# A change to a kernel

A Trainium2 kernel in raw Bass for eight cores. Each change is traced through the code before it is run; then its result is given, and at the end why.

## The inputs

From the reference program:

~~~python
D_MODEL = 2048
BATCH = 8
SEQ = 2048
DEPTH = 1
CHUNK = 64
SUB_CHUNK = 16
N_SUB = CHUNK // SUB_CHUNK
A_HEADS = 8
A_HEAD_DIM = 128
A_WIDTH = A_HEADS * A_HEAD_DIM
B_HEADS = 4
B_KEY_DIM = 128
B_VAL_DIM = 256
B_KEY_WIDTH = B_HEADS * B_KEY_DIM
B_VAL_WIDTH = B_HEADS * B_VAL_DIM
GK_RANK = 16
GATE_LOGIT_NORMALIZER = 16.0
IN_WIDTH = 4 * A_WIDTH + 2 * B_KEY_WIDTH + 2 * B_VAL_WIDTH + GK_RANK + 2 * D_MODEL
FFN_HIDDEN = -(-(8 * D_MODEL) // (3 * 256)) * 256
N_MOD = 6
EPS = 1e-6
kernel_name = "hgrn2_gla_parallel_hybrid_adaln"
def setup_inputs(seed: int = 0) -> dict:
    key = jax.random.key(seed)
    ks = jax.random.split(key, 20)
    D, L = D_MODEL, DEPTH
    def nrm(k, shape, s):
        return jax.random.normal(k, shape, jnp.float32) * s
    return {
        "x": nrm(ks[0], (BATCH, SEQ, D), 1.0),
        "c": nrm(ks[1], (BATCH, D), 1.0),
        "w_ada": nrm(ks[2], (L, D, N_MOD * D), 0.5 * D ** -0.5),
        "b_ada": nrm(ks[3], (L, N_MOD * D), 0.01),
        "norm1_w": 1.0 + nrm(ks[4], (L, D), 0.02),
        "w_in": nrm(ks[5], (L, D, IN_WIDTH), D ** -0.5),
        "w_gk2": nrm(ks[6], (L, GK_RANK, B_KEY_WIDTH), GK_RANK ** -0.5),
        "b_gk2": nrm(ks[7], (L, B_KEY_WIDTH), 0.01),
        "lb_param": nrm(ks[8], (L + 1, A_WIDTH), 0.5),
        "a_norm_w": 1.0 + nrm(ks[9], (L, A_HEAD_DIM), 0.02),
        "b_norm_w": 1.0 + nrm(ks[10], (L, B_VAL_DIM), 0.02),
        "w_up_a": nrm(ks[11], (L, A_WIDTH, D), A_WIDTH ** -0.5),
        "w_up_b": nrm(ks[12], (L, B_VAL_WIDTH, D), B_VAL_WIDTH ** -0.5),
        "w_o": nrm(ks[13], (L, D, D), D ** -0.5),
        "norm2_w": 1.0 + nrm(ks[14], (L, D), 0.02),
        "w_ffn_in": nrm(ks[15], (L, D, 2 * FFN_HIDDEN), D ** -0.5),
        "w_ffn_out": nrm(ks[16], (L, FFN_HIDDEN, D), FFN_HIDDEN ** -0.5),
        "final_norm_w": 1.0 + nrm(ks[17], (D,), 0.02),
    }
~~~

## The kernel

This version passes the check below. Parts that the changes do not touch are left out, as marked.

~~~python
import numpy as np
import concourse.bass as bass
import concourse.mybir as mybir
from concourse.bass_utils import run_bass_kernel_spmd
from contextlib import ExitStack
F32 = mybir.dt.float32
BF16 = mybir.dt.bfloat16
AF = mybir.ActivationFunctionType
ALU = mybir.AluOpType
D = 2048
T = 2048
ST = 1024
NST = T // ST
EPS = 1e-6
KB = 1024
# ... lines 16 to 18 left out
SM_NF = 128
# ... lines 20 to 24 left out
SM_CT = 167
# ... lines 26 to 43 left out
    def tick(self, *names):
        self.n += self.step
        self.events[0] += 1
        for name in names:
            self.now[name] = (self.n, self.events[0])
        return self.handle, self.step
    def at(self, *name):
        value, event = (1, 1) if self.known is None else self.known[name]
        return When(self.handle, value, self.source, event)
class Waits:
    def __init__(self, engine):
        self.engine = engine
        self.past = {}
    def wait_ge(self, when):
        if self.past.get(when.source, 0) < when.event:
            self.past[when.source] = when.event
            self.engine.wait_ge(when.handle, when.value)
class Ring:
# ... lines 62 to 66 left out
        before, self.held[i] = self.held[i], name
        self.place[name] = i
        return before
    def where(self, *name):
        return 0 if self.known is None else self.known[name]
def half(ap, hf):
    return ap[:, hf * 512:hf * 512 + 512]
def build(nc, es, known):
    book = {}
    def din(name, shape):
        return nc.dram_tensor(name, list(shape), F32, kind="ExternalInput").ap()
# ... lines 78 to 88 left out
    w_fo_d = din("w_fo_l", [16, 128, 5632])
    outT = nc.dram_tensor("outT", [16, 128, T], F32, kind="ExternalOutput").ap()
# ... lines 91 to 94 left out
    PB = es.enter_context(nc.psum_tensor("PB", [128, 4096], F32))
# ... lines 96 to 99 left out
    def r1(off, n, dt):
        return view(R1, off, n, dt)
    def r23(off, n, dt, parts=128):
        return view(R23, off, n, dt, parts)
    def cs(off, n, dt, parts=128):
        return view(CS, off, n, dt, parts)
    def psum(i):
        return PB[:, i * 512:i * 512 + 512]
    cm = cs(0, 1024, F32)
    m2 = cs(4096, 512, BF16)
    ident = cs(5120, 128, BF16)
    ones = cs(5376, 128, BF16)
    smalls = cs(5632, NSM, F32)
    mod = cs(6400, 96, F32)
    a1 = cs(6784, 16, F32)
    a2 = cs(6848, 16, F32)
# ... lines 116 to 121 stand in the diff
    nanw = cs(7120, 1, F32)
    wgk2 = cs(7168, 512, F32)
    wgkl = cs(18 * KB, 512, BF16)
    persA = [cs(9728 + h * 512, 128, F32) for h in range(8)]
    persB = [cs(13824 + h * 1024, 256, F32) for h in range(4)]
    m128 = cs(20 * KB, 512, BF16)
    one_f = cs(21 * KB, 1, F32)
    condf = cs(21 * KB + 64, 16, F32)
    def sm(c0, n=1):
        return smalls[:, c0:c0 + n]
    def modc(c0, n=1):
        return mod[:, c0:c0 + n]
    def x_chunk(s, fc):
        return xT[s, fc // 2, :, (fc % 2) * ST:(fc % 2) * ST + ST]
    hT = [r1(kc * 2048, 1024, BF16) for kc in range(16)]
    yT = [r1(32 * KB + c * 2048, 1024, BF16) for c in range(16)]
    xres = [r23(58 * KB + fc * 4096, 1024, F32) if fc < 8 else r1(32 * KB + (fc - 8) * 4096, 1024, F32) for fc in range(16)]
# ... lines 139 to 154 left out
    actT = [r23(32 * KB + j * 2048, 1024, BF16) for j in range(11)]
    sg = r23(54 * KB, 1024, F32)
    sqA = r23(90 * KB, 1024, BF16)
    sqG = [r23(0, 1024, BF16), r23(2 * KB, 1024, BF16)]
    rsG = F5
# ... lines 160 to 191 left out
    def count(name, step=1):
        source = name if step == 16 else name.split("_")[0]
        events = order.setdefault(source, [0])
        c = Count(es.enter_context(nc.semaphore(name)), step, None if known is None else known[name], source, events)
        book[name] = c.now
        return c
    def ring(name, size):
        r = Ring(size, None if known is None else known["ring " + name])
        book["ring " + name] = r.place
        return r
    tile = count("pe_tile")
    turn = count("pe_turn")
    score = count("pe_score")
    state = count("pe_state")
    outp = count("pe_outp")
# ... lines 207 to 212 stand in the diff
    act_norm = count("act_norm")
    act_setup = count("act_setup")
    dve_took = count("dve_took")
    dve_gate = count("dve_gate")
    dve_tail = count("dve_tail")
    dve_norm = count("dve_norm")
    dve_merge = count("dve_merge")
    dve_mod = count("dve_mod")
# ... lines 221 to 226 stand in the diff
    const_pool = [count(f"const_pool{i}", 16) for i in range(4)]
    wring = ring("w", 7)
    bank = ring("bank", 6)
    def took(name):
        return dve_took.at(*name) if known and name in dve_took.known else act_took.at(*name)
    def wplace(name, n, dt=BF16):
        i = wring.where(*name)
        return i, view(WR, i * 4096, n, dt)
    def hT_ready(s, kc):
        return dve_norm.at('hT', s, kc) if s == 0 and kc % 2 else act_norm.at('hT', s, kc)
    START_PLACES = [r1(32 * KB + i * 4 * KB, 2048, BF16) for i in range(8)] + [view(WR, i * 4096, 2048, BF16) for i in range(3, 7)]
    HEAD_PLACES = [r1(at * KB, 2048, BF16) for at in (40, 44, 56)]
    MERGE_PLACES = [r23(at * KB, 2048, BF16) for at in (74, 78, 82, 86)]
    FFN_PLACES = [r1(at * KB, 2048, BF16) for at in (0, 4, 8, 12)]
    def ada_place(u, kp):
        places, first = (START_PLACES, 0) if u < 4 else (HEAD_PLACES, 4) if u < 8 else (MERGE_PLACES, 8) if u < 11 else (FFN_PLACES, 11)
# ... lines 243 to 250 stand in the diff
            return [r23(56 * KB, 512, F32), r23(90 * KB, 512, F32)]
        return [r1(16 * KB, 1024, F32)]
    first_tile = [0]
    for kind, _ in HEADS:
        first_tile.append(first_tile[-1] + (4 if kind == 'A' else 6))
    ADA_TILES = {}
    for u_, at_ in ((4, 1), (5, 10), (6, 20), (7, 28)):
        for kp_ in range(8):
            ADA_TILES.setdefault(min(at_ + kp_, 26) if u_ == 6 else at_ + kp_, []).append((u_, kp_))
    ADA_TURN = {1: 4, 3: 5, 5: 6, 7: 7}
# ... lines 261 to 266 stand in the diff
        on = Waits(pe)
        paired = {}
        banks = [0]
        def weights(name, n):
            i, w = wplace(name, n)
            on.wait_ge(landed[i].at(*name))
            return w
        def free_bank(name):
            i = banks[0] % 4
            banks[0] += 1
            before = bank.put(name, i)
            if before is not None:
                on.wait_ge(took(before))
            return psum(i)
        def pair(name):
            for hf in range(2):
                i = banks[0] % 4
                banks[0] += 1
                before = bank.put((*name, hf), i)
                paired[(*name, hf)] = (i, before)
        def dense_half(name, hf, w, acts, ready=None):
            if (*name, hf) in paired:
                i, before = paired.pop((*name, hf))
                if before is not None:
                    on.wait_ge(took(before))
# ... lines 292 to 295 left out
            for kc in range(nk):
                if ready is not None:
                    on.wait_ge(ready(kc))
                mm = pe.matmul(out, w[:, kc * 128:(kc + 1) * 128], half(acts[kc], hf), start=(kc == 0), stop=(kc == nk - 1))
            mm.then_inc(*tile.tick((*name, hf)))
        def squares_sum(sq, out, name, first, last, c0=0, n=1024):
            for c in range(0, n, 512):
                mm = pe.matmul(out(c0 + c), ones, sq[:, c:c + 512], start=first, stop=last)
            mm.then_inc(*ssq.tick(name))
        def pq(c):
            return psum(4 + c // 512)
        def pr(c):
            return psum(6 + c // 512)
        def ada_turn(u, out):
            on.wait_ge(dve_mod.at('acc', u, 15))
            acc = ada_acc(u)
            n = 1024 // len(acc)
            for m in range(8):
# ... lines 314 to 319 stand in the diff
        def turn_keys(p):
            on.wait_ge(dve_gate.at(p.id, 'kdec', 1))
            on.wait_ge(pt_free[0])
            for b in range(8):
                mm = pe.transpose(pt_bf[:, b * 128:(b + 1) * 128], p.S.kdec[:, b * 128:(b + 1) * 128], ident)
            mm.then_inc(*turn.tick((p.id, 'keys')))
            pt_free[0] = act_tail.at(p.id, 'keys')
        def turn_values(p, ec):
            on.wait_ge(act_took.at(p.s, p.v[ec], 1))
            on.wait_ge(pt_free[0])
            for b in range(8):
                mm = pe.transpose(pt_bf[:, b * 128:(b + 1) * 128], p.S.val[ec][:, b * 128:(b + 1) * 128], ident)
            mm.then_inc(*turn.tick((p.id, 'val', ec)))
            pt_free[0] = act_tail.at(p.id, 'val', ec)
        def scores(p, hf):
            on.wait_ge(p_qs(p, hf))
            on.wait_ge(pa_free[0])
            for j in range(4):
                b = (4 * hf + j) * 128
                mm = pe.matmul(pa[:, j * 128:(j + 1) * 128], p.S.keys[:, b:b + 128], p.S.qs[:, b:b + 128], start=True, stop=True)
            mm.then_inc(*score.tick((p.id, hf)))
            pa_free[0] = dve_tail.at(p.id, 'masked', hf)
        def states(p, hf):
# ... lines 343 to 347 left out
            for ci in range(p.nch):
                c = p.nch * hf + ci
                if p.C == 64:
                    blk, p0, kp, bk, sl = c // 2, 64 * (c % 2), 64, (ps, po)[c % 2], ci // 2
                else:
                    blk, p0, kp, bk, sl = c, 0, 128, (ps, po)[ci // 2], ci % 2
                for ec in range(p.ne):
                    at = sl * p.dv + ec * 128
                    mm = pe.matmul(bk[:, at:at + 128], p.S.kdecT[p0:p0 + kp, blk * 128:(blk + 1) * 128],
                                   p.S.valT[ec][p0:p0 + kp, blk * 128:(blk + 1) * 128], start=True, stop=True)
            mm.then_inc(*state.tick((p.id, hf)))
            st_free[0] = [dve_tail.at(p.id, 'S', hf, p.nch - 1)]
        def outputs(p, hf, ec):
# ... lines 361 to 363 left out
            for jh in range(2):
                on.wait_ge(dve_tail.at(p.id, 'Sbf', hf, jh))
                for j in range(2 * jh, 2 * jh + 2):
# ... lines 367 to 369 left out
                    for cc in range(npc):
                        at = (j * npc + cc) * p.dv + ec * 128
                        c0 = b + cc * p.C
                        mm = pe.matmul(pa[:, j * 128 + cc * p.C:j * 128 + cc * p.C + p.C], S_bf[:, at:at + 128],
                                       p.S.qs[:, c0:c0 + p.C], start=False, stop=(cc == npc - 1))
            mm.then_inc(*outp.tick((p.id, hf, ec)))
            pa_free[0] = act_tail.at(p.id, 'osq', hf, ec)
        def head_sums(p, hf):
# ... lines 378 to 383 left out
            for ec in range(p.ne):
                mm = pe.matmul(nb, ones, p.S.sq[ec], start=(ec == 0), stop=(ec == p.ne - 1))
            mm.then_inc(*hsum.tick((p.id, hf)))
# ... lines 387 to 449 left out
        def head_B(d, p):
            for t in range(12):
                c = (d.v[0], d.v[1], d.k, d.q, d.g[0], d.g[1])[t // 2]
                if t == 2:
                    outs = [free_bank((d.s, 'gate', d.h, hf)) for hf in range(2)]
                    on.wait_ge(act_took.at(d.s, 'gkl'))
                    for hf in range(2):
                        mm = pe.matmul(outs[hf], wgk2[64 * hf:64 * hf + 64, d.h * 128:(d.h + 1) * 128], gkl[64 * hf:64 * hf + 64, :],
                                       start=True, stop=True)
                    mm.then_inc(*tile.tick((d.s, 'gate', d.h, 0), (d.s, 'gate', d.h, 1)))
# ... lines 460 to 493 left out
        pt, pa, ps, po = psum(4), psum(5), psum(6), psum(7)
        pt_bf = PB[:, 2048:2560].bitcast(BF16)
        for s in range(NST):
            if s == 0:
                on.wait_ge(dve_setup.at('ones'))
                for i in range(16):
                    on.wait_ge(act_norm.at('sq', 0, i))
                    squares_sum(sqringA[i % 2], pr, ('in', 0, i), i == 0, i == 15)
                on.wait_ge(act_norm.at('rsA'))
# ... lines 503 to 509 left out
                def low_rank_chunks(u):
                    for kc in range(4 * u, 4 * u + 4):
                        on.wait_ge(hT_ready(0, kc))
                        for hf in range(2):
                            mm = low_rank(0, kc, hf, ps, kc < 2, kc >= 14)
                    if u == 3:
                        mm.then_inc(*tile.tick((0, 'gkl')))
                def tile_chunks(n, u):
                    c = firsts[n]
                    w = weights((0, 'in', c), 2048)
                    for kc in range(4 * u, 4 * u + 4):
                        on.wait_ge(hT_ready(0, kc))
                        for hf in range(2):
# ... lines 523 to 533 stand in the diff
                pa_free = [dve_took.at(0, d.k, 1)]
                st_free = [[act_took.at(0, 'gkl'), dve_took.at('ada', 3)]]
            else:
                pt_free = [act_norm.at('rsG', s - 1)]
                pa_free = [act_norm.at('rsG', s - 1)]
                st_free = [[act_norm.at('rsG', s - 1)]]
            for i in range(NHEAD):
# ... lines 541 to 558 left out
            def sum_D(fc):
                on.wait_ge(act_norm.at('sqD', s, fc))
                squares_sum(sqD[fc % 2], pq, ('D', s, fc), fc == 0, False)
            def sum_D_half(i, hf):
                on.wait_ge(act_norm.at('sqDh', s, i, hf))
# ... lines 564 to 580 left out
            for hf in range(2):
                for i in range(6):
                    c = (i % 2) * 44 + i // 2
                    w = weights((s, 'fi', c), 2048)
                    dense_half((s, 'fi', c), hf, w, h2, (lambda kc: act_norm.at('h2', s, hf, kc)) if i == 0 else None)
                    if hf == 0 and i == 0:
                        sum_D_half(5, 1)
            ahead = [0 if s + 1 < NST else AHEAD]
            def next_input():
                n = ahead[0]
                if n >= AHEAD:
                    return
                ahead[0] += 1
# ... lines 594 to 599 stand in the diff
                    for c in (hc, 44 + hc):
                        w = weights((s, 'fi', c), 2048)
# ... lines 602 to 607 stand in the diff
                        dense_half((s, 'fo', q, fc), hf, w, actT, (lambda j: dve_took.at(s, 'fi', 44 + q * 11 + j, 1)) if fc == 0 else None)
                    if q == 3:
                        if fc > 0:
                            on.wait_ge(act_norm.at('sqG', s, fc - 1))
                            squares_sum(sqG[(fc - 1) % 2], pq, ('G', s, fc - 1), fc == 1, False)
                    elif fc % 2:
                        next_input()
                    if s == 0 and q == 0 and fc == 2:
                        on.wait_ge(act_norm.at('rsD', 0, 0))
                        ada_turn(11, pt)
            if s + 1 < NST:
                out = free_bank((s + 1, 'gkl'))
                free_bank((s + 1, 'gkl', 1))
                for kc in range(16):
                    on.wait_ge(hT_ready(s + 1, kc))
# ... lines 623 to 630 stand in the diff
        def square(x, sq, name):
            act.activation(out=sq, in_=x, func=AF.Square).then_inc(*act_norm.tick(name))
        def root(dst, src, name):
            act.activation(out=dst, in_=src, func=AF.Ln, bias=EPS, scale=1.0 / D).then_inc(*act_norm.tick((*name, 'ln')))
            on.wait_ge(act_norm.at(*name, 'ln'))
# ... lines 636 to 641 stand in the diff
        act.activation(out=omlb, in_=lb, func=AF.Identity, bias=1.0, scale=-1.0).then_inc(*act_setup.tick(('omlb',)))
        on.wait_ge(act_setup.at('omlb'))
        act.activation(out=fsc, in_=omlb, func=AF.Identity, scale=0.5).then_inc(*act_setup.tick(('fsc',)))
        act.activation(out=nanw, in_=sm(SM_ANW), func=AF.Identity, scale=-1.0).then_inc(*act_setup.tick(('nanw',)))
        act.activation(out=nbgk, in_=sm(SM_BGK, 4), func=AF.Identity, scale=-1.0).then_inc(*act_setup.tick(('nbgk',)))
        for i in range(16):
            on.wait_ge(x_landed[i // 2 * 2].at(0))
            if i >= 2:
                on.wait_ge(ssq.at('in', 0, i - 2))
            square(xall[i], sqringA[i % 2], ('sq', 0, i))
        on.wait_ge(ssq.at('in', 0, 15))
        root(rsA, PB[:, 3072:4096], ('rsA',))
        for fc in range(0, 16, 2):
            on.wait_ge(dve_mod.at('a1', fc // 4))
            on.wait_ge(dve_norm.at('xn', 0, fc))
            act.activation(out=hT[fc], in_=xall[fc], func=AF.Identity, bias=modc(fc), scale=a1[:, fc:fc + 1]).then_inc(
                *act_norm.tick(('hT', 0, fc)))
        def low_rank(s):
            on.wait_ge(tile.at(s, 'gkl'))
            i = 6 if s == 0 else bank.where(s, 'gkl')
            act.activation(out=gkl, in_=psum(i), func=AF.Copy).then_inc(*act_took.tick((s, 'gkl'), (s, 'gkl', 1)))
# ... lines 663 to 665 left out
        def take_outputs(p, hf, ec):
            o_ = o_sb[ec if p.ne > 1 else hf]
            on.wait_ge(outp.at(p.id, hf, ec))
            before = fin_before(p, hf)
            if before is not None:
                on.wait_ge(before)
# ... lines 672 to 718 left out
        def take(d, c, hf, dst, func, scale=1.0):
            on.wait_ge(tile.at(d.s, c, hf))
            act.activation(out=half(dst, hf), in_=psum(bank.where(d.s, c, hf)), func=func, scale=scale).then_inc(
# ... lines 722 to 803 left out
        pt, pa, ps, po = psum(4), psum(5), psum(6), psum(7)
        pt_bf = PB[:, 2048:2560].bitcast(BF16)
        for s in range(NST):
# ... lines 807 to 827 left out
            for fc in range(10):
                on.wait_ge(dve_took.at(s, 'o', fc, 1))
                if fc >= 2:
                    on.wait_ge(ssq.at('D', s, fc - 2))
                square(xres[fc], sqD[fc % 2], ('sqD', s, fc))
            def square_half(i, hf):
                on.wait_ge(dve_took.at(s, 'o', 10 + i, hf))
                if hf == 0 and i < 2:
                    on.wait_ge(ssq.at('D', s, 8 + i))
                elif i >= 2:
                    on.wait_ge(ssq.at('Dh', s, i - 2, hf))
                square(half(xres[10 + i], hf), half(sqD[i % 2], hf), ('sqDh', s, i, hf))
            def norm2_root(hf):
                on.wait_ge(ssq.at('Dh', s, 5, hf))
                root(half(rsD, hf), psum(4 + hf), ('rsD', s, hf))
            def norm2_chunk(hf, i):
                on.wait_ge(dve_norm.at('tm', s, hf, i))
                act.activation(out=half(h2[i], hf), in_=tmE[i % 4], func=AF.Identity, bias=modc(48 + i), scale=a2[:, i:i + 1]).then_inc(
                    *act_norm.tick(('h2', s, hf, i)))
            def take_gate(s, j, hf):
                on.wait_ge(tile.at(s, 'fi', j, hf))
                if j > 0:
                    on.wait_ge(dve_took.at(s, 'fi', 44 + j - 1, hf))
                act.activation(out=half(sg, hf), in_=psum(bank.where(s, 'fi', j, hf)), func=AF.Silu).then_inc(
                    *act_took.tick((s, 'fi', j, hf)))
            on.wait_ge(dve_mod.at('a2'))
# ... lines 854 to 875 left out
            def next_input():
# ... lines 877 to 880 left out
                if n < 16:
                    i, xc = wplace((s + 1, 'x', n), 1024, F32)
                    on.wait_ge(landed[i].at(s + 1, 'x', n))
                    if n > 0:
                        on.wait_ge(ssq.at('in', s + 1, n - 1))
                    square(xc, sqA, ('sq', s + 1, n))
                elif n == 16:
                    on.wait_ge(ssq.at('in', s + 1, 15))
                    root(PB[:, 3072:4096], PB[:, 3072:4096], ('rsI', s + 1))
                else:
                    k = n - 17
                    i, xc = wplace((s + 1, 'xx', k), 1024, F32)
                    if k == 0:
                        on.wait_ge(dve_took.at('ada', 11))
                    on.wait_ge(dve_norm.at('xn', s + 1, k))
                    act.activation(out=hT[k], in_=xc, func=AF.Identity, bias=modc(k), scale=a1[:, k:k + 1]).then_inc(
                        *act_norm.tick(('hT', s + 1, k)))
            for q in range(4):
                for j in range(3 if q == 0 else 0, 11):
                    hc = q * 11 + j
                    on.wait_ge(tile.at(s, 'fi', hc, 1))
                    on.wait_ge(dve_took.at(s, 'fi', 44 + hc - 1, 1))
                    i = bank.where(s, 'fi', hc, 0)
# ... lines 904 to 909 stand in the diff
                        if fc >= 2:
                            on.wait_ge(ssq.at('G', s, fc - 2))
                        square(xres[fc], sqG[fc % 2], ('sqG', s, fc))
                    elif fc % 2:
# ... lines 914 to 921 stand in the diff
        dve.memset(ones, 1.0).then_inc(*dve_setup.tick(('ones0',)))
        dve.memset(one_f, 1.0).then_inc(*dve_setup.tick(('ones',)))
        for t_ in persA + persB:
            dve.memset(t_, 0.0).then_inc(*dve_setup.tick(('pers',)))
        on.wait_ge(const_sp[1].at('smalls'))
        dve.tensor_tensor(out=lbt, in0=sm(SM_LB0, 8), in1=sm(SM_LB1, 8), op=ALU.subtract).then_inc(*dve_setup.tick(('lbt',)))
        on.wait_ge(act_setup.at('fsc'))
        dve.tensor_tensor(out=fof, in0=lb, in1=fsc, op=ALU.add).then_inc(*dve_setup.tick(('fof',)))
        on.wait_ge(act_setup.at('nbgk'))
        on.wait_ge(dve_setup.at('fof'))
        def ada_sum(u, kc):
            i, w, _, first = ada_place(u, kc // 2)
            acc = ada_acc(u)
# ... lines 935 to 943 stand in the diff
                on.wait_ge(dve_mod.at('acc', u, kc - 1))
            for x, a_ in enumerate(acc):
                w_ = w[:, kc % 2 * 1024 + x * n:kc % 2 * 1024 + x * n + n]
                if kc == 0:
                    op = dve.tensor_scalar(out=a_, in0=w_, scalar1=condf[:, 0:1], scalar2=None, op0=ALU.mult)
                else:
                    op = dve.scalar_tensor_tensor(out=a_, in0=w_, scalar=condf[:, kc:kc + 1], in1=a_, op0=ALU.mult, op1=ALU.add)
                if x + 1 < len(acc):
# ... lines 952 to 959 stand in the diff
                    *dve_took.tick(('ada', u)))
                on.wait_ge(dve_mod.at('sc1', u))
                dve.scalar_tensor_tensor(out=a1[:, 4 * u:4 * u + 4], in0=modc(16 + 4 * u, 4), scalar=1.0, in1=sm(SM_N1 + 4 * u, 4),
                                         op0=ALU.add, op1=ALU.mult).then_inc(*dve_mod.tick(('a1', u)))
            else:
                c0 = 32 + 8 * (u - 4)
                dve.tensor_tensor(out=modc(c0, 8), in0=src[:, 0:8], in1=sm(SM_BADA + c0, 8), op=ALU.add).then_inc(*dve_took.tick(('ada', u)))
                if u == 9:
                    on.wait_ge(dve_took.at('ada', 9))
                    dve.scalar_tensor_tensor(out=a2, in0=modc(64, 16), scalar=1.0, in1=sm(SM_N2, 16), op0=ALU.add, op1=ALU.mult).then_inc(
                        *dve_mod.tick(('a2',)))
        def first_norm(fc):
            if fc == 0:
                on.wait_ge(act_norm.at('rsA'))
            on.wait_ge(x_landed[fc // 2 * 2].at(0))
# ... lines 975 to 987 stand in the diff
                dve.tensor_scalar(out=hT[fc], in0=xall[fc], scalar1=a1[:, fc:fc + 1], scalar2=modc(fc), op0=ALU.mult, op1=ALU.add).then_inc(
                    *dve_norm.tick(('hT', 0, fc)))
        def masked(p, hf):
            on.wait_ge(score.at(p.id, hf))
            dve.tensor_tensor(out=p.masked[hf], in0=pa, in1=m2 if p.C == 64 else m128, op=ALU.mult).then_inc(
                *dve_tail.tick((p.id, 'masked', hf)))
        def states(p, hf):
# ... lines 995 to 1002 left out
            dve.tensor_copy(out=S(0), in_=p.pers if hf == 0 else S(nch)).then_inc(*dve_tail.tick((p.id, 'S', hf, -1)))
            on.wait_ge(state.at(p.id, hf))
            for ci in range(nch):
# ... lines 1006 to 1011 left out
                dve.scalar_tensor_tensor(out=S(ci + 1), in0=S(ci), scalar=p.S.ebl[:, c:c + 1], in1=bk[:, sl * dv:(sl + 1) * dv],
                                         op0=ALU.mult, op1=ALU.add).then_inc(*dve_tail.tick((p.id, 'S', hf, ci)))
# ... lines 1014 to 1019 left out
        def fin(p, hf):
            on.wait_ge(act_tail.at(p.id, 'rstd', hf))
            for ec in range(p.ne):
                if ec:
                    on.wait_ge(dve_tail.at(p.id, 'y', hf, ec - 1))
                dve.tensor_tensor(out=t_t, in0=o_sb[ec if p.ne > 1 else hf], in1=rstd_t, op=ALU.mult).then_inc(
                    *dve_tail.tick((p.id, 'yn', hf, ec)))
                on.wait_ge(dve_tail.at(p.id, 'yn', hf, ec))
                dve.scalar_tensor_tensor(out=half(p.y[ec], hf), in0=t_t, scalar=p.nw[:, ec:ec + 1], in1=half(p.S.gate[ec], hf),
                                         op0=ALU.mult, op1=ALU.mult).then_inc(*dve_tail.tick((p.id, 'y', hf, ec)))
# ... lines 1030 to 1151 left out
        def add_tile(name, fc, gt):
            on.wait_ge(tile.at(*name, 1))
            i = bank.where(*name, 0)
            dve.scalar_tensor_tensor(out=xres[fc], in0=PB[:, i * 512:i * 512 + 1024], scalar=gt, in1=xres[fc], op0=ALU.mult, op1=ALU.add).then_inc(
                *dve_took.tick((*name, 0), (*name, 1)))
        pt, pa, ps, po = psum(4), psum(5), psum(6), psum(7)
# ... lines 1158 to 1160 left out
        for s in range(NST):
            for i in range(NHEAD):
# ... lines 1163 to 1165 left out
                if s > 0 and i == 1:
                    for fc in range(16):
                        on.wait_ge(stored[fc].at(s - 1))
# ... lines 1169 to 1181 left out
            def add_half(i, hf):
# ... lines 1183 to 1185 left out
                x_ = half(xres[fc], hf)
                dve.scalar_tensor_tensor(out=x_, in0=psum(bank.where(s, 'o', fc, hf)), scalar=modc(32 + fc), in1=x_, op0=ALU.mult, op1=ALU.add).then_inc(
                    *dve_took.tick((s, 'o', fc, hf)))
            def norm2_chunk(hf, i):
                if i == 0:
                    on.wait_ge(act_norm.at('rsD', s, hf))
                if i >= 4:
                    on.wait_ge(act_norm.at('h2', s, hf, i - 4))
                elif hf == 1:
                    on.wait_ge(act_norm.at('h2', s, 0, 12 + i))
                dve.tensor_tensor(out=tmE[i % 4], in0=half(xres[i], hf), in1=half(rsD, hf), op=ALU.mult).then_inc(*dve_norm.tick(('tm', s, hf, i)))
            def act_half(j, hf):
                on.wait_ge(tile.at(s, 'fi', 44 + j, hf))
                on.wait_ge(act_took.at(s, 'fi', j, hf))
                dve.tensor_tensor(out=half(actT[j], hf), in0=psum(bank.where(s, 'fi', 44 + j, hf)), in1=half(sg, hf), op=ALU.mult).then_inc(
# ... lines 1201 to 1218 left out
            ahead = [0 if s + 1 < NST else AHEAD]
            def next_input():
                n = ahead[0]
                if n >= AHEAD:
                    return
                ahead[0] += 1
                if n >= 17:
                    k = n - 17
                    i, xc = wplace((s + 1, 'xx', k), 1024, F32)
                    if k == 0:
# ... lines 1229 to 1234 stand in the diff
                    on.wait_ge(tile.at(s, 'fi', 44 + hc, 1))
                    on.wait_ge(act_took.at(s, 'fi', hc, 1))
                    i = bank.where(s, 'fi', 44 + hc, 0)
                    dve.tensor_tensor(out=actT[j], in0=PB[:, i * 512:i * 512 + 1024], in1=sg, op=ALU.mult).then_inc(
                        *dve_took.tick((s, 'fi', 44 + hc, 0), (s, 'fi', 44 + hc, 1)))
                    if s == 0 and q == 0:
# ... lines 1241 to 1252 stand in the diff
                    *dve_norm.tick(('out', s, fc)))
    def gpsimd_program():
        pool = nc.gpsimd
        on = Waits(pool)
        slot = [0]
        pool.dma_start(out=m2, in_=cst_d[:, 128:640]).then_inc(*const_pool[0].tick(('m2',)))
        pool.dma_start(out=ident, in_=cst_d[:, 0:128]).then_inc(*const_pool[1].tick(('ident',)))
        pool.dma_start(out=wgkl, in_=w_gkl_d[:, :]).then_inc(*const_pool[2].tick(('wgkl',)))
        pool.dma_start(out=m128, in_=cst_d[:, 1664:2176]).then_inc(*const_pool[3].tick(('m128',)))
        def load(name, src, n, dt=BF16):
            i = slot[0] % 7
            slot[0] += 1
            before = wring.put(name, i)
            if before is not None:
                if before[1] == 'x':
                    on.wait_ge(act_norm.at('sq', before[0], before[2]))
                elif before[1] == 'xx':
                    on.wait_ge(act_norm.at('hT', before[0], before[2]))
                elif before[1] == 'in':
                    on.wait_ge(tile.at(before[0], before[2], 1))
                else:
                    on.wait_ge(tile.at(*before, 1))
            pool.dma_start(out=view(WR, i * 4096, n, dt), in_=src).then_inc(*landed[i].tick(name))
# ... lines 1276 to 1285 stand in the diff
                on.wait_ge(tile.at(0, 87, 1))
            pool.dma_start(out=place, in_=w_ada_d[u * 8 + kp]).then_inc(*ada_landed[i].tick((u, kp)))
        def w_in(s, c):
            load((s, 'in', c), w_in_d[c], 2048)
        on.wait_ge(x_landed[14].at(0))
        for u in range(4):
            for kp in range(8):
                ada(u, kp)
            if u == 0:
                d = heads[0][0]
                for c in (d.v[0], d.v[1], d.k):
                    w_in(0, c)
        for s in range(NST):
            for d in heads[s]:
                order = (d.q, d.f, d.v[0], d.g[0]) if d.kind == 'A' else (d.v[0], d.v[1], d.k, d.q, d.g[0], d.g[1])
# ... lines 1301 to 1307 stand in the diff
                            ada(u, kp)
            for fc in range(16):
                w_in(s, 56 + fc)
                w_in(s, 72 + fc)
                if fc:
                    load((s, 'upb', fc - 1), w_upb_d[fc - 1], 1024)
                    load((s, 'upa', fc - 1), w_upa_d[fc - 1], 1024)
                for u, kp in ada_behind(s, fc - 1):
                    ada(u, kp)
# ... lines 1317 to 1332 left out
            for q in range(4):
                for j in range(3 if q == 0 else 0, 11):
                    hc = q * 11 + j
                    load((s, 'fi', hc), w_fi_d[hc], 2048)
                    load((s, 'fi', 44 + hc), w_fi_d[44 + hc], 2048)
                    if s == 0 and q == 0:
# ... lines 1339 to 1344 stand in the diff
    def sync_program():
        sp = nc.sync
        on = Waits(sp)
        sp.dma_start(out=cm, in_=cst_d[:, 640:1664]).then_inc(*const_sp[0].tick(('cm',)))
        sp.dma_start(out=smalls, in_=smalls_d[:, :]).then_inc(*const_sp[1].tick(('smalls',)))
        sp.dma_start(out=wgk2, in_=wgk2_d[:, :]).then_inc(*const_sp[2].tick(('wgk2',)))
        for fc in range(0, 16, 2):
            sp.dma_start(out=r23(fc * 4096, 2048, F32), in_=xT[0, fc // 2]).then_inc(*x_landed[fc].tick((0,)))
        for s in range(NST):
            tok = slice(s * ST, (s + 1) * ST)
            late = range(4, 8) if s == 0 else range(0)
            on.wait_ge(dve_tail.at(heads[s][NHEAD - 1].id, 'y', 1, 0))
            for fc in range(8):
                if fc not in late:
                    sp.dma_start(out=xres[fc], in_=x_chunk(s, fc)).then_inc(*x_landed[fc].tick((s, 'res')))
            if s == 0:
                on.wait_ge(dve_mod.at('acc', 10, 15))
            for fc in late:
                sp.dma_start(out=xres[fc], in_=x_chunk(s, fc)).then_inc(*x_landed[fc].tick((s, 'res')))
# ... lines 1364 to 1374 stand in the diff
    gpsimd_program()
    sync_program()
    return book
def build_nc():
    with ExitStack() as es:
        known = build(bass.Bass("TRN2", target_bir_lowering=False), es, None)
# ... lines 1381 to 1455 left out
~~~

## The check

Each version is built for the chip and then run in the instruction-level simulator with its race detector on. The run must end, and the outputs must be finite and agree with the reference within bounds. A version can fail by a data race, a semaphore race, a deadlock, NaN or inf, wrong values, a read of memory that it has not written, or a refusal by the build. The simulator fills memory that was never written with NaN and refuses most reads of bytes that still belong to an earlier tile.

## Change 1, to the kernel above

~~~diff
--- before.py
+++ after.py
@@ -116,6 +116,7 @@
     lb = cs(6912, 8, F32)
     omlb = cs(6944, 8, F32)
     nbgk = cs(6976, 4, F32)
+    condb = cs(6992, 16, BF16)
     lbt = cs(7024, 8, F32)
     fsc = cs(7056, 8, F32)
     fof = cs(7088, 8, F32)
@@ -207,6 +208,7 @@
     hsum = count("pe_hsum")
     ssq = count("pe_ssq")
     col = count("pe_col")
+    row = count("pe_row")
     act_took = count("act_took")
     act_gate = count("act_gate")
     act_tail = count("act_tail")
@@ -221,6 +223,7 @@
     dve_setup = count("dve_setup")
     landed = [count(f"w_landed{i}", 16) for i in range(7)]
     ada_landed = [count(f"ada_landed{i}", 16) for i in range(12)]
+    kept_landed = [count(f"kept_landed{i}", 16) for i in range(11)]
     x_landed = [count(f"x_landed{i}", 16) for i in range(16)]
     stored = [count(f"stored{i}", 16) for i in range(16)]
     const_sp = [count(f"const_sp{i}", 16) for i in range(3)]
@@ -243,8 +246,6 @@
         i = ((u - first) * 8 + kp) % len(places)
         return i, places[i], len(places), first
     def ada_acc(u):
-        if u < 4:
-            return [r23(64 * KB + (u % 2) * 4 * KB, 1024, F32)]
         if u < 8:
             return [r1(60 * KB, 1024, F32)]
         if u < 11:
@@ -261,6 +262,9 @@
     def ada_behind(s, fc):
         return [((2 * (fc - 2) + x) // 8 + 8, (2 * (fc - 2) + x) % 8) for x in range(2)] if s == 0 and 2 <= fc < 14 else []
     ADA_MERGE_TURN = {6: 8, 10: 9, 14: 10}
+    GROUPS = [(0, 512), (512, 256), (768, 128), (896, 128)]
+    LAST = NST - 1
+    KEPT = [r1(fc * 2816, 1408, BF16) for fc in range(11)]
     AHEAD = 33
     def tensor_program():
         pe = nc.tensor
@@ -314,6 +318,17 @@
                 at = m * 128 % n
                 mm = pe.matmul(out[:, m:m + 1], acc[m * 128 // n][:, at:at + 128], one_f, start=True, stop=True)
             mm.then_inc(*col.tick((u,)))
+        def ada_direct(u, kps):
+            out = po[:, 8 * u:8 * u + 8]
+            for kp in kps:
+                i, w, _, _ = ada_place(u, kp)
+                on.wait_ge(ada_landed[i].at(u, kp))
+                for j in range(2):
+                    kc = 2 * kp + j
+                    for m in range(8):
+                        mm = pe.matmul(out[:, m:m + 1], w[:, j * 1024 + m * 128:j * 1024 + m * 128 + 128], condb[:, kc:kc + 1],
+                                       start=(kc == 0 and m == 0), stop=(kc == 15 and m == 7))
+                mm.then_inc(*row.tick((u, kp)))
         def low_rank(s, kc, hf, out, start, stop):
             g = 2 * hf + kc % 2
             return pe.matmul(out[32 * g:32 * g + 32, :], wgkl[:, kc * 32:(kc + 1) * 32], half(hT[kc], hf), start=start, stop=stop)
@@ -523,11 +538,17 @@
                             mm = pe.matmul(psum(2 * n + hf), w[:, kc * 128:(kc + 1) * 128], half(hT[kc], hf), start=(kc == 0), stop=(kc == 15))
                             if kc == 15:
                                 mm.then_inc(*tile.tick((0, c, hf)))
+                on.wait_ge(act_setup.at('condb'))
+                ada_direct(0, range(8))
                 for u in range(4):
-                    ada_turn(u, po[:, 8 * u:8 * u + 8])
+                    if u < 3:
+                        on.wait_ge(dve_took.at('ada', u))
+                        ada_direct(u + 1, range(3))
                     low_rank_chunks(u)
                     for n in range(3):
                         tile_chunks(n, u)
+                    if u < 3:
+                        ada_direct(u + 1, range(3, 8))
                 on.wait_ge(const_pool[1].at('ident'))
                 on.wait_ge(const_sp[2].at('wgk2'))
                 pt_free = [dve_took.at(0, d.k, 0)]
@@ -594,6 +615,30 @@
                 if 1 <= n <= 16:
                     on.wait_ge(act_norm.at('sq', s + 1, n - 1))
                     squares_sum(sqA, pr, ('in', s + 1, n - 1), n == 1, n == 16)
+            def sum_G(g, fc):
+                t0, n = GROUPS[g]
+                on.wait_ge(act_norm.at('sqG', LAST, fc, g))
+                mm = pe.matmul(PB[:, 2048 + t0:2048 + t0 + n], ones, sqG[fc % 2][:, 0:n], start=(fc == 0), stop=(fc == 15))
+                mm.then_inc(*ssq.tick(('G', LAST, fc, g)))
+            def last_quarter():
+                for g, (t0, n) in enumerate(GROUPS):
+                    for fc in range(16):
+                        if fc < 11:
+                            w = KEPT[fc]
+                            on.wait_ge(kept_landed[fc].at(fc))
+                        else:
+                            w = weights((LAST, 'fo', 3, fc), 1408)
+                        out = free_bank((LAST, 'fo', 3, fc, g))
+                        for j in range(11):
+                            if g == 0 and fc == 0:
+                                on.wait_ge(dve_took.at(LAST, 'fi', 44 + 33 + j, 1))
+                            mm = pe.matmul(out[:, 0:n], w[:, j * 128:(j + 1) * 128], actT[j][:, t0:t0 + n], start=(j == 0), stop=(j == 10))
+                        mm.then_inc(*tile.tick((LAST, 'fo', 3, fc, g)))
+                        if fc > 0:
+                            sum_G(g, fc - 1)
+                        elif g > 0:
+                            sum_G(g - 1, 15)
+                sum_G(len(GROUPS) - 1, 15)
             for q in range(4):
                 for j in range(3 if q == 0 else 0, 11):
                     hc = q * 11 + j
@@ -602,6 +647,9 @@
                         for hf in range(2):
                             dense_half((s, 'fi', c), hf, w, h2)
                     next_input()
+                if s == LAST and q == 3:
+                    last_quarter()
+                    continue
                 for fc in range(16):
                     w = weights((s, 'fo', q, fc), 1408)
                     for hf in range(2):
@@ -623,8 +671,9 @@
                     for hf in range(2):
                         mm = low_rank(s + 1, kc, hf, out, kc < 2, kc >= 14)
                 mm.then_inc(*tile.tick((s + 1, 'gkl')))
-            on.wait_ge(act_norm.at('sqG', s, 15))
-            squares_sum(sqG[1], pq, ('G', s, 15), False, True)
+            if s != LAST:
+                on.wait_ge(act_norm.at('sqG', s, 15))
+                squares_sum(sqG[1], pq, ('G', s, 15), False, True)
     def scalar_program():
         act = nc.scalar
         on = Waits(act)
@@ -636,6 +685,7 @@
             act.activation(out=dst, in_=dst, func=AF.Exp, scale=-0.5).then_inc(*act_norm.tick(name))
         on.wait_ge(const_sp[1].at('smalls'))
         act.activation(out=condf, in_=sm(SM_CT, 16), func=AF.Silu).then_inc(*act_setup.tick(('cond',)))
+        act.activation(out=condb, in_=sm(SM_CT, 16), func=AF.Silu).then_inc(*act_setup.tick(('condb',)))
         on.wait_ge(dve_setup.at('lbt'))
         act.activation(out=lb, in_=lbt, func=AF.Sigmoid).then_inc(*act_setup.tick(('lb',)))
         on.wait_ge(act_setup.at('lb'))
@@ -904,6 +954,21 @@
                     act.activation(out=sg, in_=PB[:, i * 512:i * 512 + 1024], func=AF.Silu).then_inc(
                         *act_took.tick((s, 'fi', hc, 0), (s, 'fi', hc, 1)))
                     next_input()
+                if s == LAST and q == 3:
+                    for g, (t0, n) in enumerate(GROUPS):
+                        for fc in range(16):
+                            on.wait_ge(dve_took.at(s, 'fo', 3, fc, g))
+                            if fc >= 2:
+                                on.wait_ge(ssq.at('G', s, fc - 2, g))
+                            elif g > 0:
+                                on.wait_ge(ssq.at('G', s, 14 + fc, g - 1))
+                            square(xres[fc][:, t0:t0 + n], sqG[fc % 2][:, 0:n], ('sqG', s, fc, g))
+                            if fc == 1 and g > 0:
+                                p0, pn = GROUPS[g - 1]
+                                root(sg[:, p0:p0 + pn], PB[:, 2048 + p0:2048 + p0 + pn], ('rsG', s, g - 1))
+                    on.wait_ge(ssq.at('G', s, 15, g))
+                    root(sg[:, t0:t0 + n], PB[:, 2048 + t0:2048 + t0 + n], ('rsG', s, g))
+                    continue
                 for fc in range(16):
                     if q == 3:
                         on.wait_ge(dve_took.at(s, 'fo', 3, fc, 1))
@@ -914,8 +979,9 @@
                         next_input()
             if s + 1 < NST:
                 low_rank(s + 1)
-            on.wait_ge(ssq.at('G', s, 15))
-            root(rsG, PB[:, 2048:3072], ('rsG', s))
+            if s != LAST:
+                on.wait_ge(ssq.at('G', s, 15))
+                root(rsG, PB[:, 2048:3072], ('rsG', s))
     def vector_program():
         dve = nc.vector
         on = Waits(dve)
@@ -935,9 +1001,8 @@
             n = 1024 // len(acc)
             on.wait_ge(ada_landed[i].at(u, kc // 2))
             if kc == 0:
-                before = u - 2 if u < 4 else u - 1
-                if before >= 0:
-                    on.wait_ge(col.at(before))
+                if u > 4:
+                    on.wait_ge(col.at(u - 1))
                 if u == 11:
                     on.wait_ge(tile.at(0, 87, 1))
             else:
@@ -952,8 +1017,10 @@
                     op.then_inc(*dve_mod.tick(('part', u, kc)))
             op.then_inc(*dve_mod.tick(('acc', u, kc)))
         def ada_col(u, src):
-            on.wait_ge(col.at(u))
+            if u >= 4:
+                on.wait_ge(col.at(u))
             if u < 4:
+                on.wait_ge(row.at(u, 7))
                 dve.tensor_tensor(out=modc(16 + 4 * u, 4), in0=src[:, 0:4], in1=sm(SM_BADA + 16 + 4 * u, 4), op=ALU.add).then_inc(
                     *dve_mod.tick(('sc1', u)))
                 dve.tensor_tensor(out=modc(4 * u, 4), in0=src[:, 4:8], in1=sm(SM_BADA + 4 * u, 4), op=ALU.add).then_inc(
@@ -975,13 +1042,8 @@
             dve.tensor_tensor(out=xall[fc], in0=xall[fc], in1=rsA, op=ALU.mult).then_inc(*dve_norm.tick(('xn', 0, fc)))
         on.wait_ge(act_setup.at('cond'))
         for u in range(4):
-            for kc in range(16):
-                ada_sum(u, kc)
-                if u > 0 and kc < 8 and kc % 2 == 1:
-                    first_norm(4 * u + kc // 2)
-            if u == 0:
-                for fc in range(4):
-                    first_norm(fc)
+            for fc in range(8) if u == 0 else range(4 * u + 4, min(4 * u + 8, 16)):
+                first_norm(fc)
             ada_col(u, psum(7)[:, 8 * u:8 * u + 8])
             for fc in (4 * u + 1, 4 * u + 3):
                 on.wait_ge(dve_mod.at('a1', u))
@@ -1229,6 +1291,28 @@
                         on.wait_ge(act_norm.at('rsI', s + 1))
                     on.wait_ge(landed[i].at(s + 1, 'xx', k))
                     dve.tensor_tensor(out=xc, in0=xc, in1=PB[:, 3072:4096], op=ALU.mult).then_inc(*dve_norm.tick(('xn', s + 1, k)))
+            def last_out(g, fc):
+                t0, n = GROUPS[g]
+                on.wait_ge(act_norm.at('rsG', LAST, g))
+                x_ = xres[fc][:, t0:t0 + n]
+                dve.scalar_tensor_tensor(out=x_, in0=x_, scalar=sm(SM_NF + fc), in1=sg[:, t0:t0 + n], op0=ALU.mult, op1=ALU.mult).then_inc(
+                    *dve_norm.tick(('out', LAST, fc, g)))
+            def last_quarter():
+                for g, (t0, n) in enumerate(GROUPS):
+                    done = 0
+                    for fc in range(16):
+                        on.wait_ge(tile.at(LAST, 'fo', 3, fc, g))
+                        x_ = xres[fc][:, t0:t0 + n]
+                        dve.scalar_tensor_tensor(out=x_, in0=psum(bank.where(LAST, 'fo', 3, fc, g))[:, 0:n], scalar=modc(80 + fc), in1=x_,
+                                                 op0=ALU.mult, op1=ALU.add).then_inc(*dve_took.tick((LAST, 'fo', 3, fc, g)))
+                        while g > 0 and fc >= 3 and done < min(16, (fc - 2) * 3 // 2):
+                            last_out(g - 1, done)
+                            done += 1
+                    while g > 0 and done < 16:
+                        last_out(g - 1, done)
+                        done += 1
+                for fc in range(16):
+                    last_out(len(GROUPS) - 1, fc)
             for q in range(4):
                 for j in range(3 if q == 0 else 0, 11):
                     hc = q * 11 + j
@@ -1241,12 +1325,17 @@
                         ada_sum(11, 2 * (j - 3))
                         ada_sum(11, 2 * (j - 3) + 1)
                     next_input()
+                if s == LAST and q == 3:
+                    last_quarter()
+                    continue
                 for fc in range(16):
                     if s == 0 and q == 0 and fc == 3:
                         ada_col(11, pt)
                     add_tile((s, 'fo', q, fc), fc, modc(80 + fc))
                     if q < 3 and fc % 2:
                         next_input()
+            if s == LAST:
+                continue
             on.wait_ge(act_norm.at('rsG', s))
             for fc in range(16):
                 dve.scalar_tensor_tensor(out=xres[fc], in0=xres[fc], scalar=sm(SM_NF + fc), in1=rsG, op0=ALU.mult, op1=ALU.mult).then_inc(
@@ -1276,10 +1365,12 @@
         def ada(u, kp):
             i, place, n, first = ada_place(u, kp)
             before = (u - first) * 8 + kp - n
-            if before >= 0:
+            if before >= 0 and first == 0:
+                on.wait_ge(row.at(before // 8, before % 8))
+            elif before >= 0:
                 on.wait_ge(dve_mod.at('acc', first + before // 8, 2 * (before % 8) + 1))
             elif first == 4:
-                on.wait_ge(dve_mod.at('acc', 3, 15))
+                on.wait_ge(row.at(3, 7))
             elif first == 8:
                 on.wait_ge(dve_tail.at(heads[0][NHEAD - 1].id, 'y', 1, 0))
             elif first == 11:
@@ -1301,7 +1392,7 @@
                 for n, c in enumerate(order):
                     if d.id != (0, 0) or n >= 3:
                         if d.id == (0, 0) and n == 3:
-                            on.wait_ge(dve_mod.at('acc', 3, 15))
+                            on.wait_ge(row.at(3, 7))
                         w_in(s, c)
                     if s == 0:
                         for u, kp in ADA_TILES.get(first_tile[d.i] + n - 3, []):
@@ -1339,6 +1430,10 @@
                         ada(11, j - 3)
                     next_input()
                 for fc in range(16):
+                    if s == LAST and q == 3 and fc < 11:
+                        on.wait_ge(tile.at(s, 87, 1))
+                        pool.dma_start(out=KEPT[fc], in_=w_fo_d[fc, :, q * 1408:(q + 1) * 1408]).then_inc(*kept_landed[fc].tick((fc,)))
+                        continue
                     load((s, 'fo', q, fc), w_fo_d[fc, :, q * 1408:(q + 1) * 1408], 1408)
                     if q < 3 and fc % 2:
                         next_input()
@@ -1364,11 +1459,21 @@
             on.wait_ge(tile.at(s, 'upa', 15, 1))
             for fc in range(8, 16):
                 sp.dma_start(out=xres[fc], in_=x_chunk(s, fc)).then_inc(*x_landed[fc].tick((s, 'res')))
+            if s == LAST:
+                for g, (t0, n) in enumerate(GROUPS):
+                    for a in range(0, 16, 4):
+                        on.wait_ge(dve_norm.at('out', s, a + 3, g))
+                        at = r23(58 * KB + a * 4096, 4096, F32) if a < 8 else r1(32 * KB + (a - 8) * 4096, 4096, F32)
+                        sp.dma_start(out=outT[a:a + 4, :, s * ST + t0:s * ST + t0 + n].rearrange("f p t -> p f t"),
+                                     in_=at.rearrange("p (f t) -> p f t", t=ST)[:, :, t0:t0 + n]).then_inc(*stored[a].tick((s, g)))
+                continue
             for fc in range(16):
                 on.wait_ge(dve_norm.at('out', s, fc))
                 sp.dma_start(out=outT[fc, :, tok], in_=xres[fc]).then_inc(*stored[fc].tick((s,)))
+        for a in range(0, 16, 4):
+            on.wait_ge(stored[a].at(LAST, len(GROUPS) - 1))
         for fc in range(16):
-            on.wait_ge(stored[fc].at(NST - 1))
+            on.wait_ge(stored[fc].at(0))
     tensor_program()
     scalar_program()
     vector_program()
~~~

### Trace

1. Hunks in order.
 - `condb`: 16 BF16 at CS 6992.
 - Counts `row` (pe) and `kept_landed` ×11 (DMA).
 - `ada_acc` loses u<4; `GROUPS`, `LAST`, `KEPT` (R1 `fc * 2816`) are added.
 - PE: `ada_direct` accumulates u=0..3 into bank 7 and replaces `ada_turn` there.
 - PE: `sum_G` and `last_quarter` replace q==3 for the last s, with sums in columns 2048+t0. The final `squares_sum` is skipped for LAST.
 - ACT: writes `condb`; squares and roots per group into `sg`; the old rsG root is skipped for LAST.
 - DVE: the `ada_sum` calls for u<4 go, `ada_col` waits on `row`, `first_norm` is regrouped, and `last_out`/`last_quarter` are added.
 - Pool: waits on `row`; KEPT DMAs for fc<11.
 - SP: grouped stores, final waits.

2. `condb` space. `nbgk` ends at 6976+16=6992; `condb` takes 32 bytes to 7024, where `lbt` begins. No overlap. ACT writes it, and PE waits `act_setup.at('condb')` before its first read. Both matmul operands are bf16 and the output is an fp32 column, so the operands are legal. Rounding the conditioning vector to bf16 costs about 2^-9 relative per term, about the same as for the bf16 weights already in use.

3. Does the start flag in bank 7 destroy a sum? `start=(kc == 0 and m == 0)`. For u=0 the first matmul clears the bank's written bits; m=1..7 at kc=0 then find clear bits and overwrite; kc=1..15 add. The Trainium skill (PSUM page) gives this as a legal idiom for disjoint columns. At u=1 the start clears the bits again, when u=0's group is already finished. Only bits go, so columns 0:8 keep their data. `low_rank` writes `ps` (bank 6) and the tiles `psum(2 * n + hf)` use banks 0..5. No other open group shares bank 7.

4. Does DVE read bank 7 while PE writes it? `ada_col(0)` waits `row.at(0, 7)`. PE waits `dve_took.at('ada', u)` before `ada_direct(u + 1, range(3))`. That tick sits on the second of two DVE reads of `src`. The last read, u=3, is covered by `st_free` holding `dve_took.at('ada', 3)`. Closed, by bank as well as by byte. The earlier `rsA` read of banks 6 and 7 is covered by PE's wait on `act_norm.at('rsA')`.

5. Start-up slots. There are 32 loads over 12 places. Load 12, (1,4), waits `row.at(0, 0)`; load 31, (3,7), waits row index 19, which is (2,3). PE runs u=0 kp 0..7 first, on loads 0..7, which need no release, so there is no cycle. DVE's first eight `first_norm` calls depend on x and `rsA` only; then 8..11, 12..15 and an empty range make all 16. `a1` for u=0 follows row(0,7), then hT 0..3, which is what `low_rank_chunks(0)` asks for.

6. Places reused after start-up. HEAD_PLACES and ring slots 3.. wait `row.at(3, 7)`, which PE reaches after reading every START place. DVE's `ada_acc(4)` at R1 60 KB overlaps START place 7, now read by PE. DVE first waits `ada_landed` for (4,0), a DMA issued only after row(3,7), so the reuse is ordered. The waits on the removed `acc` ticks for u<4 have both been moved to `row`, in the printed lines.

7. KEPT. Eleven places end at 10·2816+2816=30976 bytes, below `yT`/`xres` at 32 KB. The DMA waits `tile.at(s, 87, 1)`, the last merge input tile, so hT of s=1 is dead. Could `h2` or a norm temporary live there? At s=0 `next_input` writes hT of s=1 over the same 32 KB while `fi` tiles still read `h2`, so `h2` is elsewhere. Norm temporaries are in lines left out, but at q==3 Pool has just passed ring waits on recent `fi` tiles, which follow all of norm2. PE waits `kept_landed[fc].at(fc)`. For fc 11..15 five ring loads remain and nothing is put over them, so calling `weights` four times is sound.

8. Working banks. `free_bank` takes 0..3 and waits `took(before)`; DVE ticks `(LAST, 'fo', 3, fc, g)`, so every name resolves. `sqG` reuse: at g>0, fc=0 waits ssq 14 of g-1 and fc=1 waits ssq 15. That second wait also gates the root of g-1. Byte ordering holds.

9. Where do the group sums lie? `PB[:, 2048 + t0:...]`:
 - g0: 2048..2560, bank 4.
 - g1: 2560..2816, bank 5.
 - g2: 2816..2944, bank 5.
 - g3: 2944..3072, bank 5.
 Start on g2 clears bits in bank 5, but PE issues `sum_G(1, 15)` at fc=0 of g2, before `sum_G(2, 0)` at fc=1. Values are safe from the flag.

10. Is the root of g1 ordered against g2's sums in the same bank? ACT during g2: square fc=0, square fc=1, then `root(sg[:, 512:768], PB[:, 2560:2816], ...)`, whose Ln reads bank 5. PE during g2: `sum_G(2, 0)` waits only `sqG(LAST, 0, 2)`; `sum_G(2, 1)` waits only `sqG(LAST, 1, 2)`. Both squares are earlier on ACT than the Ln. After the square of fc=1, ACT starts the Ln, and that same tick releases PE's `sum_G(2, 1)`, which writes 2816..2944 of bank 5 on all 128 partitions.

11. Does some other wait stop PE? `free_bank` for g2 fc=2 and fc=3 waits only on DVE took ticks four tiles back. The first DVE step behind the root is `last_out(1, 0)`, which waits `rsG(LAST, 1)` and comes after DVE took fc=3 of g2. PE therefore has no dependence on it until it wants fc=8's bank, last held by fc=4. `sum_G(2, 1)`, (2,2) and so on precede that. Nothing orders the Ln against them.

12. What that amounts to. The Trainium skill (PSUM page) says an engine reading and TensorE writing one bank × quadrant at once is a collision even at disjoint columns, and must be guarded by bank. Here the pair is unordered and released by one tick, so overlap is likely. The same pair occurs again with the root of g2 against the sums of g3. Between g0 and g1 the banks differ, so that boundary is clean.

13. Remaining places. `sg` is last read by the final `actT` product, before the DVE ticks that ACT awaits. `last_out` follows `rsG`, which follows all squares of its group, so its in-place write is ordered. SP waits `out` for a+3 per group, and four adjacent `xres` chunks are contiguous on both sides of the split. Final waits ask for the full count on `stored[0,4,8,12]`; the others hold only s=0. Semaphores grow by 12, to 90, below the 256 on the core, of which some are reserved.

14. Forecast. Start-up rework, KEPT loads and stores close. The fault is step 10: an ACT read of bank 5 and PE writes to bank 5 that nothing orders, met in the last quarter at g2. It should be reported as a PSUM bank conflict. The remaining doubt is whether disjoint columns of one bank count for the detector; the values themselves would otherwise be right.

Verdict before the run: it fails with a data race (chance of passing: 27 in 100).

### Result

The version failed with a data race.

~~~text
PsumBankConflict: PSUM bank conflict (core 0): Activation READ(PB) and the earlier PE WRITE(PB) both use PSUM bank 5, partitions 0-31, and nothing orders them: the earlier instruction is PE instruction #18727 and engine Activation is only synchronized with PE instructions through #18726.
Prior Instruction I-20397 :  PE Matmult out=[dt.float32@PB_set+2816:[[4096, 128], [1, 128]]] in=[dt.bfloat16@R23_set:[[47104, 128], [1, 128]], dt.bfloat16@CS_set+2688:[[11264, 128], [1, 128]]] start_tensor_calc=True stop_tensor_calc=False tile_size=(128, 128) tile_position=(0, 0)  update:S[pe_ssq]++1
Current Instruction I-23021 : ACT Activation out=[dt.float32@R23_set+14336:[[23552, 128], [1, 256]]] in=[dt.float32@PB_set+2560:[[4096, 128], [1, 256]], 0.000001, 0.00048828125, 0] func=ActivationFunctionType.Ln  update:S[act_norm]++1
~~~

## Trying a fix

Step 10 found it. The ACT READ at PB+2560 of width 256 is g1's Ln. PE WRITE #18727 at PB+2816, with its start flag, is already `sum_G(2, 0)`, one sum before the one stressed; ACT is ordered only through #18726. Four groups need four banks: `psum(4 + g)`.

~~~diff
--- before.py
+++ after.py
@@ -619,5 +619,5 @@
                 t0, n = GROUPS[g]
                 on.wait_ge(act_norm.at('sqG', LAST, fc, g))
-                mm = pe.matmul(PB[:, 2048 + t0:2048 + t0 + n], ones, sqG[fc % 2][:, 0:n], start=(fc == 0), stop=(fc == 15))
+                mm = pe.matmul(psum(4 + g)[:, 0:n], ones, sqG[fc % 2][:, 0:n], start=(fc == 0), stop=(fc == 15))
                 mm.then_inc(*ssq.tick(('G', LAST, fc, g)))
             def last_quarter():
@@ -966,7 +966,7 @@
                             if fc == 1 and g > 0:
                                 p0, pn = GROUPS[g - 1]
-                                root(sg[:, p0:p0 + pn], PB[:, 2048 + p0:2048 + p0 + pn], ('rsG', s, g - 1))
+                                root(sg[:, p0:p0 + pn], psum(4 + g - 1)[:, 0:pn], ('rsG', s, g - 1))
                     on.wait_ge(ssq.at('G', s, 15, g))
-                    root(sg[:, t0:t0 + n], PB[:, 2048 + t0:2048 + t0 + n], ('rsG', s, g))
+                    root(sg[:, t0:t0 + n], psum(4 + g)[:, 0:n], ('rsG', s, g))
                     continue
                 for fc in range(16):
~~~

Groups 0 to 3 now sum in banks 4 to 7, so no root shares a bank with the next group's sums, g2 against g3 included. Counts and waits stay as they are. In the last quarter `free_bank` takes banks 0 to 3 and `next_input` does nothing, so banks 6 and 7 should be idle; their earlier readers precede the square that PE awaits. The remaining risk is a fault hidden in g2, g3 or the grouped stores. Chance of passing: 88 in 100.

The patched version passed the check.

The run passed, so banks 4 to 7 serve without conflict in the simulator, g2 against g3 included; it was not run on a chip. The patch cures the fault and gives up no overlap, only two more banks. "Four groups need four banks" is false: alternating banks 4 and 5 would do, since the square that frees `sum_G(2, 0)` follows g0's root on ACT. That the earlier readers of banks 6 and 7 are done by then rests partly on lines left out.

## Why change 1 failed

The deciding rule comes from the message and from the Trainium skill's PSUM page: two engines on one bank × quadrant must be ordered, even at disjoint columns.

Before change 1, s=1 had a single root of `PB[:, 2048:3072]`, behind `ssq.at('G', s, 15)`, and no sums followed it. A chip would be harmed whenever the accesses overlap: the page reports PSUM_COLLISION and wrong reads. Not run on a chip.

The trace in hindsight. Step 10 decided it, though its emphasis falls on `sum_G(2, 1)`.

Step 11 is false: "`sum_G(2, 1)`, (2,2) and so on precede that. Nothing orders the Ln against them." The square of (2, 2) follows the Ln on ACT, and `root` waits for its 'ln' tick before Exp, so (2, 2) onward is ordered. Only (2, 0) and (2, 1) are unordered with that Ln. Its claim that PE has no dependence on `last_out(1, 0)` "until it wants fc=8's bank" is false too: `sum_G(2, 4)`, issued at fc=5, waits for the square of fc=4, which waits for DVE's took of fc=4, and that follows `last_out(1, 0)` on DVE.

Step 6 miscounts in "have both been moved to `row`". Three such waits moved: two in `ada`, one before `w_in`.

Step 7's placing of `h2` and the norm temporaries partly rested on left-out lines. Step 14's doubt is settled: disjoint columns in one bank count. The patched version's run showed no other fault in the simulator.

To carry over. When a PSUM reduction is split into pipelined column groups, map each group to its bank and 32-partition quadrants, and check that one group's read-out is ordered against any other group's matmuls in the same bank and quadrant; disjoint columns are not enough.
